# A change to a kernel

A Trainium2 kernel in raw Bass. Each change is traced through the code before it is run; then its result is given, and at the end why.

## The inputs

From the reference program:

~~~python
D_MODEL = 1024
BATCH = 1
SEQ = 1024
DEPTH = 1
DEC_BATCH = 8
DEC_SEQ = 16
PAST_LEN = 256
CHUNK = 64
N_HEADS_A = 16
HEAD_DIM = 64
D_ATT = N_HEADS_A * HEAD_DIM
D_RNN = D_MODEL
N_RNN_BLOCKS = 16
RNN_BLOCK = D_RNN // N_RNN_BLOCKS
CONV_WIDTH = 4
RGLRU_C = 8.0
N_GROUPS = 4
EXPERTS_PER_GROUP = 8
N_EXPERTS = N_GROUPS * EXPERTS_PER_GROUP
TOP_K = 2
D_EXPERT = 512
Q_BLOCK = 128
MOE_BLOCK = 128
FORGET_BIAS_INIT = 2.0
EPS = 1e-6
D_IN = 3 * D_ATT + N_HEADS_A + 2 * D_RNN
SPLITS = [D_ATT, 2 * D_ATT, 3 * D_ATT, 3 * D_ATT + N_HEADS_A, 3 * D_ATT + N_HEADS_A + D_RNN]
kernel_name = 'fox_rglru_hmoe_stream_step'
~~~

The reference program's inputs, by name, type and shape:

~~~text
x_prompt: float32 [1, 1024, 1024]
x_sample: float32 [8, 16, 1024]
cache_k: float32 [1, 8, 256, 16, 64]
cache_v: float32 [1, 8, 256, 16, 64]
cache_logf: float32 [1, 8, 256, 16]
state_conv: float32 [1, 8, 3, 1024]
state_h: float32 [1, 8, 1024]
c_prompt: float32 [1, 1024]
c_sample: float32 [8, 1024]
w_mod: float32 [1, 1024, 6144]
b_mod: float32 [1, 6144]
norm1: float32 [1, 1024]
w_in: float32 [1, 1024, 5136]
b_f: float32 [1, 16]
conv_w: float32 [1, 4, 1024]
conv_b: float32 [1, 1024]
w_r: float32 [1, 16, 64, 64]
b_r: float32 [1, 1024]
w_i: float32 [1, 16, 64, 64]
b_i: float32 [1, 1024]
rglru_lambda: float32 [1, 1024]
w_gate: float32 [1, 1024, 2048]
b_gate: float32 [1, 2048]
w_pa: float32 [1, 1024, 1024]
w_pb: float32 [1, 1024, 1024]
w_out: float32 [1, 1024, 1024]
norm2: float32 [1, 1024]
w_rg: float32 [1, 1024, 4]
b_rg: float32 [1, 4]
w_re: float32 [1, 1024, 32]
b_re: float32 [1, 32]
w1: float32 [1, 32, 1024, 512]
w3: float32 [1, 32, 1024, 512]
w2: float32 [1, 32, 512, 1024]
norm_f: float32 [1024]
~~~

## The kernel

This version passes the check below. Parts that the changes do not touch are left out, as marked.

~~~python
from contextlib import ExitStack
import concourse.bass as bass
from concourse import mybir
from concourse.alu_op_type import AluOpType as ALU
F32 = mybir.dt.float32
I32 = mybir.dt.int32
U32 = mybir.dt.uint32
F32R = mybir.dt.float32r
ACT = mybir.ActivationFunctionType
AX_X = mybir.AxisListType.X
P = 128
D = 1024
CH = D // P
SEQ = 1024
DB, DS = 8, 16
SMP = DB * DS
TOK = SEQ + SMP
# ... lines 18 to 26 left out
NE = GR * EG
# ... lines 28 to 39 left out
        self.eng, self.sem, self.base, self.n = eng, sem, 0, 0
# ... lines 41 to 47 left out
def trunk(nc, a, o):
    (y_p, y_s, k_p, v_p, lf_p, cv_p, h_p, k_s, v_s, lf_s, cv_s, h_s) = o
    with ExitStack() as ctx:
        sems = {}
        def sem(name):
            if name not in sems:
                sems[name] = nc.alloc_semaphore(name=name)
            return sems[name]
# ... lines 56 to 62 left out
        def sb(name, shape, dt=F32):
            t = ctx.enter_context(nc.sbuf_tensor(name, shape, dt))
            at[name] = nc.sbuf_base - 4 * shape[1] if dt == F32 and len(shape) == 2 else None
            return t
# ... lines 67 to 70 left out
        WR = sb("weights", [P, 8192])
# ... lines 72 to 95 left out
        ident = sb("ident", [P, P])
# ... lines 97 to 102 left out
        qTs = sb("qTs", [P, CH, SMP])
# ... lines 104 to 111 left out
        h2_d = dram("h2_d", [TOK, D])
# ... lines 113 to 115 left out
        PS = ctx.enter_context(nc.psum_tensor("PS", [P, 8, 512], F32))
        def banks(b, n, parts=P):
            return PS[0:parts, b:b + n, :].rearrange("p b n -> p (b n)")
# ... lines 119 to 288 left out
        OVER = float(4 * TOK)
        rt = taken(kTs.rearrange("p c n -> p (c n)"))
        g8, gm, em = (rt(NT, 8) for _ in range(3))
        gi, ei = (rt(2, 8).bitcast(U32) for _ in range(2))
        gif, eid = rt(2), rt(2, 2)
        lge, em32, pen = (rt(2, NE) for _ in range(3))
        rj = rt(NT, 2)
        V = rt(2, NT, 2)
# ... lines 297 to 302 stand in the diff
        OS = [rt(2, 2, NE) for _ in range(2)]
        rke = rt(2, NE)
        rt = taken(mixtmp)
        OPall = rt(2 * NT, P)
        OP = [[rt(P) for _ in range(2)] for _ in range(2)]
        Mrun = rt(2, NE)
        msk, qj, sj, slj, roj = (rt(2 * NT) for _ in range(5))
        rt = taken(mixtmp)
        ex, cmpb = rt(2 * NT, NE), rt(MORE, NE)[0:1]
        cmp9, cmp8 = rt(NE, 8), rt(2 * NT, 8)
        tot, nb, endb, startb = (rt(NE) for _ in range(4))
        mf = rt(MORE)[0:1]
        selv = view(mixtmp, 2 * NT * P, 2, 2 * NT)
        wts = sb("wts", [P, 2, NT])
        slots = sb("slots", [P, 2 * NE], U32)
        dest, rows = slots[:, 0:NE], slots[:, NE:2 * NE]
        meta = sb("meta", [1, MORE + 1], I32)
# ... lines 320 to 324 left out
        ewl = [part(f"ew_lo{u}", n, UNIT * k, 4, 512) for u, (n, _, k) in enumerate(raw_at)]
        ewh = [part(f"ew_hi{u}", n, UNIT * k, 4, 512) for u, (n, k) in enumerate(hi_at)]
        xg = [view(WR, D * j, D) for j in range(2)]
        xTh, xTl = part("xT_hi", "weights", D * 2, CH, P), part("xT_lo", "weights", D * 3, CH, P)
        yo = [view(WR, D * (4 + j), D) for j in range(2)]
# ... lines 330 to 335 stand in the diff
            if s == 0 and u < 4:
                return u, 0
            if s == NE - 1 and u >= 4:
                return u, NE - 1
            w = (u + 4) % NU
            return w, (s - 1 if w >= 4 else s + 1 if w in (2, 3) else s)
        def hidden_at(s):
            return (xTh[:, 0:DE // P, :], xTl[:, 0:DE // P, :]) if isinstance(s, int) and s == NE - 1 else (hhTh, hhTl)
# ... lines 344 to 347 left out
        x2_ps, first_ps = [banks(2 * j, 2) for j in range(3)], banks(6, 2)
# ... lines 349 to 358 left out
        copy, tt, ts, stt = nc.vector.tensor_copy, nc.vector.tensor_tensor, nc.vector.tensor_scalar, nc.vector.scalar_tensor_tensor
        act, mm, tr = nc.scalar.activation, nc.tensor.matmul, nc.tensor.transpose
        def lo_of(eng, lo, x, hi):
            return eng.tensor_tensor(lo, x, hi.bitcast(F32), ALU.subtract)
# ... lines 363 to 374 left out
        with nc.Block() as block:
# ... lines 376 to 453 left out
            def _(e):
# ... lines 455 to 463 left out
                for q in range(4):
                    rows_ = slice(32 * q, 32 * q + 32)
                    e.tensor_copy(fold[rows_, :], ident[rows_, 32 * q:32 * q + NC_]).then_inc(sem("fold"), 1)
# ... lines 467 to 475 left out
                for n in range(2):
                    for k in range(4 - 2 * n):
                        e.wait_ge(sem("wv_hi"), n * 4 + k + 1)
                        lo_of(e, wvl[n][:, 2 * k:2 * k + 2, :], wv[n][:, 2 * k:2 * k + 2, :], wvh[n][:, 2 * k:2 * k + 2, :]).then_inc(sem("wv_loP"), 1)
                e.wait_ge(sem("qk_hi"), 1)
                lo_of(e, wql, wq, wqh).then_inc(sem("qk_lo"), 1)
            @block.scalar
            def _(e):
# ... lines 484 to 494 left out
                def put_x(t):
                    e.wait_ge(sem("xn_T"), t + 1)
                    act(xT[:, :, t * P:(t + 1) * P], banks(turn_bank[t], 2).rearrange("p (c n) -> p c n", c=CH), ACT.Copy).then_inc(sem("xc_A"), 1)
# ... lines 498 to 504 left out
                def split_v(n, k):
                    e.wait_ge(sem(f"wv_in{n}{k}"), 16)
                    act(wvh[n][:, 2 * k:2 * k + 2, :], wv[n][:, 2 * k:2 * k + 2, :], ACT.Copy).then_inc(sem("wv_hi"), 1)
                def put_v(q):
                    n, t = divmod(q, NT)
                    e.wait_ge(sem("v_mm"), q + 1)
                    act(vtok[:, t, 512 * n:512 * (n + 1)], PS[:, v_bank(q), :], ACT.Copy).then_inc(sem("v_evA"), 1)
# ... lines 512 to 539 left out
                act(hTh[:, :, SEQ:TOK], h_samp.rearrange("p (c n) -> p c n", c=CH), ACT.Copy).then_inc(sem("h_hi"), 1)
# ... lines 541 to 543 left out
                act(wfh, wf, ACT.Copy).then_inc(sem("wf_hi"), 1)
# ... lines 545 to 563 left out
                for q in range(NT + 1, 2 * NT, 2):
                    put_v(q)
                    if q == NT + 3:
                        e.wait_ge(sem("w0_in"), 32)
                        act(wqh, wq, ACT.Copy).then_inc(sem("w0_hi"), 1)
                        e.wait_ge(sem("lf"), 1)
                        act(wkh, wk, ACT.Copy).then_inc(sem("w0_hi"), 1)
                    if q == NT + 5:
                        e.wait_ge(sem("clf_ps"), 1)
                        act(Fs[:, :, 0:PAST], banks(4, 4, H).rearrange("p (b n) -> p b n", b=DB), ACT.Copy).then_inc(sem("Fs_old"), 1)
                for n in range(G3):
                    e.wait_ge(sem("q0_mm"), n + 1)
                    act(qb[0][:, n * NG:(n + 1) * NG], PS[:, 4 + n, 0:NG], ACT.Copy, scale=-(HD ** -0.5)).then_inc(sem("q0_ev"), 1)
                e.wait_ge(sem("wq_in"), 16)
                act(wqh, wq, ACT.Copy).then_inc(sem("qk_hi"), 1)
            @block.vector
            def _(e):
# ... lines 581 to 586 left out
                ts(col[:, 2 * CH:], PS[:, 6, CH * NC_ + 2 * CH:CH * NC_ + 3 * CH], 1.0, None, ALU.add).then_inc(sem("col"), 1)
                nc.vector.memset(onesw, 1.0).then_inc(sem("onesw"), 1)
                def norm_tile(t):
# ... lines 590 to 592 left out
                    ts(xt[t], xt[t], rst1[:, t:t + 1], None, ALU.mult).then_inc(sem("xn_made"), 1)
                def put_x(t):
                    e.wait_ge(sem("xn_T"), t + 1)
                    copy(xT[:, :, t * P:(t + 1) * P], banks(turn_bank[t], 2).rearrange("p (c n) -> p c n", c=CH)).then_inc(sem("xc_D"), 1)
# ... lines 597 to 599 left out
                def scale_shift(m):
                    e.wait_ge(sem("col"), 2)
                    e.wait_ge(sem("mod_col"), m + 1)
                    for c in (2 * m, 2 * m + 1):
                        at_ = 256 + 2 * NC_ * c
                        ts(A1[:, c, :], PS[:, 6, at_ + NC_:at_ + 2 * NC_], col[:, 2 * CH + c:2 * CH + c + 1], col[:, c:c + 1], ALU.add, ALU.mult).then_inc(sem("ab"), 1)
                        ts(B1[:, c, :], PS[:, 6, at_:at_ + NC_], col[:, CH + c:CH + c + 1], None, ALU.add).then_inc(sem("ab"), 1)
                def put_h(k):
# ... lines 608 to 615 left out
                    ts(full, xT[:, c, cols], A1[:, c, 0:1], B1[:, c, 0:1], ALU.mult, ALU.add).then_inc(sem("h_f"), 1)
                    e.wait_ge(sem("h_f"), k + 1)
                    e.wait_ge(sem("h_hi"), k + 1)
                    lo_of(nc.vector, hTl[:, c, cols], full, hTh[:, c, cols]).then_inc(sem("h_lo"), 1)
                def split_v(n, k):
                    e.wait_ge(sem("wv_hi"), n * 4 + k + 1)
                    lo_of(nc.vector, wvl[n][:, 2 * k:2 * k + 2, :], wv[n][:, 2 * k:2 * k + 2, :], wvh[n][:, 2 * k:2 * k + 2, :]).then_inc(sem("wv_loD"), 1)
# ... lines 623 to 664 left out
                tt(h_samp4, banks(6, 2).rearrange("p (c b t) -> p c b t", c=CH, b=DB), by_batch(A1), ALU.mult).then_inc(sem("h_s"), 1)
# ... lines 666 to 669 left out
                lo_of(nc.vector, hTl[:, :, SEQ:TOK], h_samp.rearrange("p (c n) -> p c n", c=CH), hTh[:, :, SEQ:TOK]).then_inc(sem("h_lo"), 1)
                put_v(7)
                e.wait_ge(sem("wf_hi"), 1)
                lo_of(nc.vector, wfl, wf, wfh).then_inc(sem("wf_lo"), 1)
# ... lines 674 to 679 left out
                ts(lf, fz, 0.0, None, ALU.min).then_inc(sem("lf0"), 1)
# ... lines 681 to 690 left out
                ts(sp4, pT[:, :, R_LAM], -1.0, 0.0, ALU.mult, ALU.max).then_inc(sem("spd"), 1)
# ... lines 692 to 694 left out
                ts(sp8[:], sp4, -8.0, None, ALU.mult).then_inc(sem("spd"), 1)
                e.wait_ge(sem("spd"), 3)
                ts(sp4, sp4, 4.0, None, ALU.mult).then_inc(sem("sp4"), 1)
                put_v(NT + 4)
                e.wait_ge(sem("w0_hi"), 1)
                lo_of(nc.vector, wql, wq, wqh).then_inc(sem("w0_lo"), 1)
                e.wait_ge(sem("w0_hi"), 2)
                lo_of(nc.vector, wkl, wk, wkh).then_inc(sem("w0_lo"), 1)
# ... lines 703 to 713 left out
            def _(e):
# ... lines 715 to 719 left out
                tr(PS[:, 6, CH * NC_:CH * NC_ + 3 * CH], prm, ident[0:3 * CH, 0:3 * CH]).then_inc(sem("cT_ps"), 1)
# ... lines 721 to 914 left out
        with nc.Block() as block:
            @block.sync
            def _(e):
# ... lines 918 to 1019 left out
                def panels(m):
                    for k, (s, off) in enumerate((("xb_mm", W_X), ("gb_mm", W_G))):
                        if m is not None:
                            e.wait_ge(sem(s), m * 3)
                        e.dma_start(wx[k], w_in[:, :, bass.ds((0 if m is None else m) * P + off, P)]).then_inc(sem(f"wx_in{k}"), 16)
                def blocks(i, j):
                    e.wait_ge(sem(f"ri_done{j}"), i)
                    for k, nm in enumerate(("w_r", "w_i")):
                        for q in range(2):
                            e.dma_start(bw[j][q * HD:(q + 1) * HD, k, q * HD:(q + 1) * HD],
                                        a[nm][0, bass.ds((i * 2 + j) * 2 + q, 1)].rearrange("a c d -> (a c) d")).then_inc(sem(f"bw_in{j}"), 16)
# ... lines 1031 to 1100 left out
            def _(e):
                def split_qk(p, keys):
                    e.wait_ge(sem("qk_hi"), p * 2 + keys - 1)
                    lo_of(e, wkl if keys else wql, wk if keys else wq, wkh if keys else wqh).then_inc(sem("qk_lo"), 1)
# ... lines 1105 to 1188 left out
            def _(e):
# ... lines 1190 to 1263 left out
                def put_probs(b, g):
                    e.wait_ge(sem("s_tp"), 2 * b + g + 1)
                    act(PTs[b % 2][:, g, :, :], PS[:, 6, 0:3 * P].rearrange("p (k n) -> p k n", k=3), ACT.Copy).then_inc(sem("s_ptA"), 1)
                def put_values(b):
                    e.wait_ge(sem("spv"), b + 1)
                    act(osb[b % 2].rearrange("p g n -> p (g n)"), PS[:, 7, 0:256], ACT.Copy).then_inc(sem("o_ev"), 1)
                def put_o(b):
                    e.wait_ge(sem("ot2_mm"), b + 1)
                    act(oas[0:HD, :, b * DS:(b + 1) * DS], PS[0:HD, 7, 256:512].rearrange("p (c n) -> p c n", c=CH)[:, :, 0:DS], ACT.Copy).then_inc(sem("so_A"), 1)
# ... lines 1273 to 1302 left out
                def split_x(k, m):
                    e.wait_ge(sem(f"wx_in{k}"), m * 16 + 16)
                    act(wxh[k], wx[k], ACT.Copy).then_inc(sem(f"wx_hi{k}"), 1)
# ... lines 1306 to 1309 left out
                def gates(i, j):
                    m = i * 2 + j
                    e.wait_ge(sem("scan"), m)
                    for n in range(G3):
# ... lines 1314 to 1318 left out
                        act(rr[:, cols], PS[:, b, 0:NG], ACT.Sigmoid, bias=pT[:, bass.ds(m, 1), R_BR]).then_inc(sem("sig"), 1)
                        act(ii[:, cols], PS[:, b + 1, 0:NG], ACT.Sigmoid, bias=pT[:, bass.ds(m, 1), R_BI]).then_inc(sem("sig"), 1)
# ... lines 1321 to 1323 left out
                    act(Rr, rr, ACT.Exp, scale=sp8[:, bass.ds(m, 1)]).then_inc(sem("decay"), 1)
# ... lines 1325 to 1327 left out
                    act(rr, rr, ACT.Tanh, scale=sp4[:, bass.ds(m, 1)]).then_inc(sem("tanh"), 1)
                    e.wait_ge(sem("tanh"), m + 1)
                    act(rr, rr, ACT.Sqrt).then_inc(sem("root"), 1)
                def split_m(k):
                    e.wait_ge(sem(f"wm_in{mix_slot[k]}"), mix_turn[k] * 16 + 16)
                    act(wmh[mix_slot[k]], wm[mix_slot[k]], ACT.Copy).then_inc(sem(f"wm_hi{mix_slot[k]}"), 1)
                def step(new, old, more=True):
                    if new:
# ... lines 1336 to 1339 left out
                        for n in range(G3):
                            e.wait_ge(sem("xb_mm"), m * 3 + n + 1)
                            if n < 2:
                                act(xbuf[j][:, 3 + n * NG:3 + (n + 1) * NG], PS[:, n, 0:NG], ACT.Copy).then_inc(sem(f"xb_ev{j}"), 1)
                            else:
                                act(xbuf[j][:, 3 + n * NG:3 + SEQ], PS[:, n, 0:SEQ - n * NG], ACT.Copy).then_inc(sem(f"xb_ev{j}"), 1)
                                act(xbs[j][:, :, 3:3 + DS], PS[:, n, SEQ - n * NG:NG].rearrange("p (b t) -> p b t", b=DB), ACT.Copy).then_inc(sem(f"xb_ev{j}"), 1)
# ... lines 1347 to 1380 left out
                def split_oa(n):
# ... lines 1382 to 1384 left out
                    for c in range(0, CH, 2):
                        act(oah[:, c:c + 2, :], oa[:, c:c + 2, :], ACT.Copy).then_inc(sem("oa_hi"), 1)
                def split_ob(n):
# ... lines 1388 to 1392 left out
                    for c in range(0, CH, 2):
                        act(obh[:, c:c + 2, :], obT[:, c:c + 2, n * NG:(n + 1) * NG], ACT.Copy).then_inc(sem("ob_hi"), 1)
# ... lines 1395 to 1413 left out
                act(hrow, banks(6, 2, 36), ACT.Copy).then_inc(sem("hrow"), 1)
# ... lines 1415 to 1421 left out
                for k in range(2 * LEAD, len(mix_order)):
# ... lines 1423 to 1431 left out
                    if k in wo_first:
# ... lines 1433 to 1436 left out
                        act(woh[0][:, c:c + 2, :], wo[0][:, c:c + 2, :], ACT.Copy).then_inc(sem("wo0_hi"), 1)
                    if k in mt_first:
# ... lines 1439 to 1441 left out
                        act(mth[j], mt[j], ACT.Copy).then_inc(sem("mt_first_hi"), 1)
                e.wait_ge(sem("hc_out"), 64)
            @block.vector
            def _(e):
# ... lines 1446 to 1473 left out
                def norm(g, hh):
# ... lines 1475 to 1479 left out
                    ts(row, row, rl[:, u:u + 1], None, ALU.mult).then_inc(sem(f"norm{hh}"), 1)
# ... lines 1481 to 1543 left out
                def put_keys(b):
                    e.wait_ge(sem("kc_ps"), 2 * b + 2)
                    copy(kcT[b % 2][:, 4:8, 0:PAST], banks(2, 2).rearrange("p (c n) -> p c n", c=4)).then_inc(sem("kc_D"), 1)
# ... lines 1547 to 1558 left out
                def norm(b, g):
# ... lines 1560 to 1563 left out
                    ts(sS[b % 2][:, g, :], sS[b % 2][:, g, :], rl[:, q:q + 1], None, ALU.mult).then_inc(sem("s_pn"), 1)
# ... lines 1565 to 1604 left out
                def recur(i, j):
# ... lines 1606 to 1624 left out
                    copy(hc[:, bass.ds(m, 1), 0:1], hb[:, SEQ - 1:SEQ].rearrange("p (a n) -> p a n", a=1)).then_inc(sem("h_cp"), 1)
                    copy(hc[:, bass.ds(m, 1), 1:9], hb[:, SEQ:TOK].rearrange("p (a b t) -> p a b t", a=1, b=DB)[:, :, :, DS - 1]).then_inc(sem("h_cp"), 1)
                    e.wait_ge(sem(f"gb_ev{j}"), i * 3 + 3)
                    e.wait_ge(sem("scan"), m + 1)
                    tt(obT[:, bass.ds(m, 1), :], hb.rearrange("p (a n) -> p a n", a=1), gel[j].rearrange("p (a n) -> p a n", a=1), ALU.mult).then_inc(sem(f"y_made{j}"), 1)
# ... lines 1630 to 1641 left out
                def split_m(k):
                    e.wait_ge(sem(f"wm_hi{mix_slot[k]}"), mix_turn[k] + 1)
                    lo_of(nc.vector, wml[mix_slot[k]], wm[mix_slot[k]], wmh[mix_slot[k]]).then_inc(sem(f"wm_lo{mix_slot[k]}"), 1)
# ... lines 1645 to 1657 left out
                def split_oa(n):
                    for c in range(0, CH, 2):
                        e.wait_ge(sem("oa_hi"), n * 4 + c // 2 + 1)
                        lo_of(nc.vector, oal[:, c:c + 2, :], oa[:, c:c + 2, :], oah[:, c:c + 2, :]).then_inc(sem("oa_lo"), 1)
                def split_ob(n):
                    cols = slice(n * NG, (n + 1) * NG)
                    for c in range(0, CH, 2):
                        e.wait_ge(sem("ob_hi"), n * 4 + c // 2 + 1)
                        lo_of(nc.vector, obl[:, c:c + 2, cols], obT[:, c:c + 2, cols], obh[:, c:c + 2, :]).then_inc(sem("ob_lo"), 1)
# ... lines 1667 to 1675 left out
                for k in range(2 * LEAD, len(mix_order)):
# ... lines 1677 to 1685 left out
                    if k in wo_first:
                        c = wo_first[k]
                        e.wait_ge(sem("wo0_hi"), c // 2 + 1)
                        lo_of(nc.vector, wol[0][:, c:c + 2, :], wo[0][:, c:c + 2, :], woh[0][:, c:c + 2, :]).then_inc(sem("wo0_lo"), 1)
                    if k in mt_first:
                        e.wait_ge(sem("mt_first_hi"), mt_first[k] + 1)
                        lo_of(nc.vector, mtl[mt_first[k]], mt[mt_first[k]], mth[mt_first[k]]).then_inc(sem("mt_first_lo"), 1)
# ... lines 1693 to 1696 left out
            def _(e):
# ... lines 1698 to 1830 left out
                def turn_sample_probs(b, g):
# ... lines 1832 to 1836 left out
                    tr(PS[0:DS, 6, 2 * P:3 * P], sS[b % 2][:, g, PAST:LK], ident[:]).then_inc(sem("s_tp"), 1)
# ... lines 1838 to 1956 left out
        with nc.Block() as block:
            @block.sync
            def _(e):
                def rows_in(j, at):
                    e.dma_start(xo[j], cut(xp[bass.ds(at, P), :], xo[j])).then_inc(sem(f"xo_in{j}"), 16)
# ... lines 1962 to 1981 left out
                def load_units(ex_id, s, units):
                    for u in units:
                        w, n = place(u, s)
                        if not isinstance(n, int) or n:
                            e.wait_ge(sem(f"e_mm{w}"), n)
# ... lines 1987 to 1990 left out
                for b in range(DB):
                    e.dma_start(G2[1][b * DS:(b + 1) * DS], spread(mod_d[b + 1:b + 2, bass.ds(5 * D, D)], DS)).then_inc(sem("g2_in"), 16)
                e.wait_ge(sem("h2_made0"), PT_ // 2 + 2)
                load_units(slice(0, 1), 0, (2, 3))
                e.dma_start(G2[0], spread(mod_d[0:1, bass.ds(5 * D, D)])).then_inc(sem("g2_in"), 16)
# ... lines 1996 to 2004 left out
                with e.Fori(0, MORE) as i:
                    with e.If(i < more):
                        ex_id = e.value_load(meta[0:1, bass.ds(i, 1)], min_val=0, max_val=NE - 1)
                        load_units(bass.ds(ex_id, 1), i + NE, range(NU))
# ... lines 2009 to 2021 left out
            def _(e):
                def split_mt(j, n):
                    e.wait_ge(sem(f"mt_hi{j}"), n)
                    lo_of(e, mtl[j], mt[j], mth[j]).then_inc(sem(f"mt_lo{j}"), 1)
                e.iota(iotaf, [[1, P]], base=0, channel_multiplier=0, allow_small_or_imprecise_dtypes=True).then_inc(sem("iotas"), 1)
                e.iota(grp.rearrange("p (g x) -> p g x", g=GR), [[1, GR], [0, EG]], base=0, channel_multiplier=0, allow_small_or_imprecise_dtypes=True).then_inc(sem("iotas"), 1)
                e.iota(thr, [[P, 9]], base=0, channel_multiplier=0, allow_small_or_imprecise_dtypes=True).then_inc(sem("iotas"), 1)
# ... lines 2029 to 2034 stand in the diff
                    e.wait_ge(sem(f"x1_made{j}"), n + 1)
                    if n:
                        e.wait_ge(sem(f"ht_mm{j}"), n)
                        e.wait_ge(sem(f"h2_out{j}"), n * 16)
                    if t < LAST:
                        e.tensor_tensor(cut(h2[j], A2[0]), cut(x1b[:, t, :], A2[0]), A2[0], ALU.mult).then_inc(sem(f"pre{j}"), 1)
                    else:
                        e.tensor_tensor(half_of(h2[j], 0), half_of(x1b[:, t, :], 0), half_of(A2[1], 0)[:, 0, :], ALU.mult).then_inc(sem(f"pre{j}"), 1)
# ... lines 2043 to 2050 stand in the diff
                                         bounds_check=2 * TOK - 1, oob_is_err=False).then_inc(sem("yx_out" if s == NE - 1 else f"y_out{s % 2}"), 16)
                e.wait_ge(sem("h2_out0"), 16 * (PT_ // 2 + 1))
                e.wait_ge(sem("h2_out1"), 16 * (PT_ // 2))
# ... lines 2054 to 2064 stand in the diff
                scatter(NE - 1)
                count = e.alloc_register("count3")
                more = e.value_load(meta[0:1, MORE:MORE + 1], min_val=0, max_val=MORE - 1)
                with e.Fori(0, MORE) as i:
                    with e.If(i < more):
                        e.wait_ge(sem("tx_mm"), i + NE)
# ... lines 2071 to 2073 left out
                        e.indirect_dma_start(out=xg[0], out_offset=None, in_=h2_d, in_offset=bass.IndirectOffsetOnAxis(ap=gidx[:], axis=0),
                                             bounds_check=TOK - 1, oob_is_err=False).then_inc(sem("xgx_in"), 16)
# ... lines 2076 to 2078 left out
                        e.indirect_dma_start(out=y2_d, out_offset=bass.IndirectOffsetOnAxis(ap=didx[:], axis=0), in_=yo[0], in_offset=None,
                                             bounds_check=2 * TOK - 1, oob_is_err=False).then_inc(sem("yx_out"), 16)
# ... lines 2081 to 2088 left out
            def _(e):
                def split_mt(j, n):
                    e.wait_ge(sem(f"mt{j}"), n * 16)
                    act(mth[j], mt[j], ACT.Copy).then_inc(sem(f"mt_hi{j}"), 1)
                e.wait_ge(sem("wo1_in"), 16)
                for c in range(0, CH, 2):
                    act(woh[1][:, c:c + 2, :], wo[1][:, c:c + 2, :], ACT.Copy).then_inc(sem("wo_hi"), 1)
# ... lines 2096 to 2109 left out
                def send(t):
                    j, n = t % 2, t // 2
                    e.wait_ge(sem(f"h2_made{j}"), n + 1 + (t == LAST))
                    e.dma_start(h2_d[t * P:(t + 1) * P, :], h2[j]).then_inc(sem(f"h2_out{j}"), 16)
                def put_h2(t):
# ... lines 2115 to 2118 left out
                    if t == LAST:
                        act(h2T[j][:, 0:4, :], PS[:, 4, :].rearrange("p (c n) -> p c n", c=4), ACT.Copy).then_inc(sem(f"ht_D{j}"), 1)
                        e.wait_ge(sem(f"ht_mm{j}"), n + 2)
                    act(h2T[j][:, 4:8, :], PS[:, 5, :].rearrange("p (c n) -> p c n", c=4), ACT.Copy).then_inc(sem(f"ht_A{j}"), 1)
# ... lines 2123 to 2136 left out
                def split(u, s):
                    w, n = place(u, s)
                    e.wait_ge(sem(f"eu_in{w}"), n * 16 + 16)
                    if not isinstance(n, int) or n:
                        e.wait_ge(sem(f"e_mm{w}"), n)
                    act(ewh[w], ew[w], ACT.Copy).then_inc(sem(f"eu_hi{w}"), 1)
                def first_x(k):
                    e.wait_ge(sem("tx_mm" if k else "tx_half"), 1)
# ... lines 2145 to 2151 stand in the diff
                    if not isinstance(s, int) or s:
                        e.wait_ge(sem("eh"), s)
                    act(hs, PS[:, 2, :], ACT.Silu).then_inc(sem("silu"), 1)
                def put_h(s):
                    e.wait_ge(sem("eh_T"), s + 1)
                    act(hidden_at(s)[0], PS[:, 4, :].rearrange("p (c n) -> p c n", c=DE // P), ACT.Copy).then_inc(sem("hhT_A"), 1)
                def put_y(s, k):
                    j = s % 2 if isinstance(s, int) else 0
                    if k == 0 and not isinstance(s, int):
# ... lines 2161 to 2163 left out
                    w, n = place(5, s)
                    e.wait_ge(sem(f"e_mm{w}"), n + 1)
                    act(yo[j][:, 512 * k:512 * (k + 1)], PS[:, 5 + k, :], ACT.Copy).then_inc(sem("yo_A"), 1)
# ... lines 2167 to 2215 left out
                def first(t):
# ... lines 2217 to 2219 left out
                    act(first_ps, y01[0][t], ACT.Copy, scale=wts[:, 0, t:t + 1]).then_inc(sem("y0w"), 1)
# ... lines 2221 to 2239 left out
            def _(e):
                for c in range(0, CH, 2):
                    e.wait_ge(sem("wo_hi"), c // 2 + 1)
                    lo_of(nc.vector, wol[1][:, c:c + 2, :], wo[1][:, c:c + 2, :], woh[1][:, c:c + 2, :]).then_inc(sem("wo_lo"), 1)
# ... lines 2244 to 2330 left out
                def rank(t):
# ... lines 2332 to 2337 left out
                    for k in range(2):
                        ts(OP[t % 2][k], iotaf, rj[:, t, k:k + 1], None, ALU.is_equal).then_inc(sem("OP"), 1)
                e.wait_ge(sem("iotas"), 6)
# ... lines 2341 to 2352 left out
                ts(bias_b, ssq_a, 1.0 / D, eps, ALU.mult, ALU.add).then_inc(sem("bias_b"), 1)
# ... lines 2354 to 2358 left out
                choose(LAST - 1)
                choose(LAST)
                rank(LAST - 1)
                rank(LAST)
                e.wait_ge(sem("tab_mm"), NT)
# ... lines 2364 to 2372 stand in the diff
                    step(nc.vector.reciprocal(pg, pg))
                    e.wait_ge(sem("eexp"), 1)
                    step(ts(den, ed, 1.0, None, ALU.add))
                    step(nc.vector.reciprocal(den, den))
                    step(tt(wts[:, 0, :], pg, den, ALU.mult))
# ... lines 2378 to 2388 left out
                def place_rows():
# ... lines 2390 to 2392 left out
                    step(stt(out=slj, in0=qj, scalar=float(NE - 1), in1=sj, op0=ALU.add, op1=ALU.add))
# ... lines 2394 to 2403 left out
                def split(u, s):
                    w, n = place(u, s)
                    e.wait_ge(sem(f"eu_hi{w}"), n + 1)
                    lo_of(nc.vector, ewl[w], ew[w], ewh[w]).then_inc(sem(f"eu_lo{w}"), 1)
                def first_x(k):
                    e.wait_ge(sem("xT_A" if k else "xT_Ah"), 1)
                    lo_of(nc.vector, xTl[:, 4 * k:4 * k + 4, :], PS[:, k, :].rearrange("p (c n) -> p c n", c=4), xTh[:, 4 * k:4 * k + 4, :]).then_inc(sem("xT_D" if k else "xT_Dh"), 1)
                def put_x(s):
                    e.wait_ge(sem("xT_A"), s + 1)
                    lo_of(nc.vector, xTl, banks(0, 2).rearrange("p (c n) -> p c n", c=CH), xTh).then_inc(sem("xT_D"), 1)
                def gated(s):
                    w, n = place(3, s)
                    e.wait_ge(sem(f"e_mm{w}"), n + 1)
                    e.wait_ge(sem("silu"), s + 1)
                    if not isinstance(s, int) or s:
                        e.wait_ge(sem("eh_T"), s)
                    tt(hh_, hs, PS[:, 3, :], ALU.mult).then_inc(sem("eh"), 1)
                def put_h(s):
                    e.wait_ge(sem("hhT_A"), s + 1)
                    hi, lo = hidden_at(s)
                    lo_of(nc.vector, lo, PS[:, 4, :].rearrange("p (c n) -> p c n", c=DE // P), hi).then_inc(sem("hhT_D"), 1)
                def last_y():
                    w, n = place(5, NE - 1)
# ... lines 2427 to 2432 stand in the diff
                first_x(1)
                split(2, 0)
                split(3, 0)
# ... lines 2436 to 2441 stand in the diff
                        split(0, s + 1)
# ... lines 2443 to 2450 stand in the diff
                        split(3, s + 1)
                    else:
                        split(4, s)
                        put_h(s)
# ... lines 2455 to 2461 left out
                with e.Fori(0, MORE) as i:
                    with e.If(i < more):
                        s = i + NE
                        so.turn(i, 3)
                        so.did(ts(slotv, slotv, 1.0, None, ALU.add))
                        so.wait()
                        so.did(ts(msk, slj, slotv[:, 0:1], None, ALU.is_equal))
# ... lines 2469 to 2474 left out
                        ts(gidx[:], PS[:, 7, 129:130], OVER, None, ALU.add).then_inc(sem("gidx"), 1)
                        ts(didx[:], PS[:, 7, 128:129], OVER, None, ALU.add).then_inc(sem("gidx"), 1)
# ... lines 2477 to 2508 left out
            def _(e):
# ... lines 2510 to 2532 left out
                def route(t):
# ... lines 2534 to 2539 left out
                    for c in range(CH):
                        if c % 4 == 0:
                            e.wait_ge(sem(f"ht_A{j}" if c else f"ht_D{j}"), n + 1)
                        last = mm(logits_of(t), h2T[j][:, c, :], wr[:, c, :], start=c == 0, stop=c == CH - 1)
                    last.then_inc(sem(f"lg_mm{j}"), 1)
                def rank(t):
                    if t:
# ... lines 2547 to 2550 left out
                        mm(ranks_of(t), ones[:], Mrun[:, t % 2, :], start=True, stop=False)
                    e.wait_ge(sem("M"), t + 1)
                    mm(ranks_of(t), upper[:], M[:, t % 2, :], start=t == 0, stop=True).then_inc(sem("rank_mm"), 1)
                def table(t):
                    e.wait_ge(sem("OS"), t + 1)
                    e.wait_ge(sem("OP"), 2 * t + 2)
                    for k in range(2):
# ... lines 2558 to 2566 stand in the diff
                        if k:
                            last.then_inc(sem(f"out_mm{j}"), 1)
                turn_h2(0)
                for t in range(2, LAST):
                    j, n = t % 2, t // 2
# ... lines 2572 to 2574 left out
                    if t >= 3:
                        table(t - 3)
# ... lines 2577 to 2583 left out
                table(LAST - 3)
# ... lines 2585 to 2589 left out
                table(LAST - 2)
                route(LAST - 1)
                turn_h2(LAST)
                route(LAST)
                rank(LAST - 1)
                rank(LAST)
# ... lines 2596 to 2601 stand in the diff
                        e.wait_ge(sem(f"xg_in{j}"), s // 2 * 16 + 16)
                    else:
                        e.wait_ge(sem("xgx_in"), (s - (NE - 1)) * 16)
                    for c in range(CH):
                        last = tr(PS[:, c // 4, (c % 4) * P:(c % 4 + 1) * P], xg[j].rearrange("p (n c) -> p c n", c=CH)[:, c, :], ident[:])
                        if isinstance(s, int) and s == 0 and c == 3:
                            last.then_inc(sem("tx_half"), 1)
                    last.then_inc(sem("tx_mm"), 1)
                def unit(u, s, out, lh, ll, first, end):
                    w, n = place(u, s)
                    e.wait_ge(sem(f"eu_lo{w}"), n + 1)
                    for c in range(4):
                        mm(out, lh(c), ewl[w][:, c, :], start=first and c == 0, stop=False)
                        mm(out, ll(c), ewh[w][:, c, :], start=False, stop=False)
                        last = mm(out, lh(c), ewh[w][:, c, :], start=False, stop=end and c == 3)
                    last.then_inc(sem(f"e_mm{w}"), 1)
                def gate_up(s):
                    for u in range(4):
                        if isinstance(s, int) and s == 0 and u == 0:
                            e.wait_ge(sem("xT_Ah"), 1)
                            e.wait_ge(sem("xT_Dh"), 1)
                        elif u == (1 if isinstance(s, int) and s == 0 else 0):
                            e.wait_ge(sem("xT_A"), s + 1)
                            e.wait_ge(sem("xT_D"), s + 1)
                        unit(u, s, PS[:, 2 + u // 2, :], lambda c: xTh[:, 4 * (u % 2) + c, :], lambda c: xTl[:, 4 * (u % 2) + c, :], u % 2 == 0, u % 2 == 1)
                def turn_hidden(s):
                    e.wait_ge(sem("eh"), s + 1)
                    for c in range(DE // P):
                        last = tr(PS[:, 4, c * P:(c + 1) * P], hh_.rearrange("p (n c) -> p c n", c=DE // P)[:, c, :], ident[:])
                    last.then_inc(sem("eh_T"), 1)
                def down(s, units=(4, 5)):
                    hi, lo = hidden_at(s)
                    if 4 in units:
                        e.wait_ge(sem("hhT_A"), s + 1)
                        e.wait_ge(sem("hhT_D"), s + 1)
                        if not isinstance(s, int) or s:
                            e.wait_ge(sem("yo_A"), s * 2)
                    for u in units:
                        w, n = place(u, s)
                        e.wait_ge(sem(f"eu_lo{w}"), n + 1)
                        for q in range(4):
                            c, k, out = 2 * (u - 4) + q // 2, q % 2, PS[:, 5 + q % 2, :]
                            mm(out, hi[:, c, :], ewl[w][:, q, :], start=c == 0, stop=False)
                            mm(out, lo[:, c, :], ewh[w][:, q, :], start=False, stop=False)
                            last = mm(out, hi[:, c, :], ewh[w][:, q, :], start=False, stop=c == 3)
                        last.then_inc(sem(f"e_mm{w}"), 1)
                turn_rows(0, 0)
# ... lines 2649 to 2655 stand in the diff
                        down(s - 1, (4,))
                    turn_hidden(s)
                down(NE - 2, (5,))
                down(NE - 1)
                more = e.value_load(meta[0:1, MORE:MORE + 1], min_val=0, max_val=MORE - 1)
                with e.Fori(0, MORE) as i:
                    with e.If(i < more):
                        e.wait_ge(sem("OPx"), i + 1)
                        for q in range(2 * NT):
                            last = mm(PS[:, 7, 128:130], OPall[:, q, :], selv[:, :, q], start=q == 0, stop=q == 2 * NT - 1)
                        last.then_inc(sem("tabx_mm"), 1)
                        turn_rows(0, i + NE)
# ... lines 2668 to 2670 left out
                def residual(i):
# ... lines 2672 to 2674 left out
                    for k in range(2):
                        mm(x2_of(t)[:, 512 * k:512 * (k + 1)], ident[:], x1b[:, t, 512 * k:512 * (k + 1)], start=True, stop=False)
# ... lines 2677 to 2709 left out
~~~

## The check

Each version is built for the chip and then run in the instruction-level simulator with its race detector on. The run must end, and the outputs must be finite and agree with the reference within bounds. A version can fail by a data race, a semaphore race, a deadlock, NaN or inf, wrong values, a read of memory that it has not written, or a refusal by the build. The simulator fills memory that was never written with NaN and refuses most reads of bytes that still belong to an earlier tile. The race detector takes semaphore waits and drains, with what follows from them, as order. Queue order serves between TensorE's matmuls and transposes, except in the row-tile case below; on another engine it does not order a compute instruction's write after an earlier compute instruction's read, whatever the distance. It also counts as data races, when nothing orders them, two engines on one PSUM bank and 32-partition quadrant, reads included; two matmuls from different row tiles of one tiling mode into one bank and quadrant; and two Pool instructions in which different Q7 cores both read or both write the same 16 partitions, the cores being counted from each operand's start partition. A wait on an engine's compute instruction covers its earlier compute instructions. Most reads of SBUF or PSUM bytes last written under another tensor's name are refused, padding included.

## Change 1, to the kernel above

~~~diff
--- before.py
+++ after.py
@@ -297,6 +297,7 @@
         oh4, ed, den, pg = rt(NT, GR), rt(NT), rt(NT), rt(NT)
         iotaf, grp, thr = rt(P), rt(NE), rt(9)
         slotv = rt(1)
+        rowsf, quarter = rt(NE), rt(1)
         rt = taken(qTs[:].rearrange("p c n -> p (c n)"))
         E = rt(NT, 2, NE)
         M = rt(2, NE)
@@ -330,6 +331,10 @@
         hs, hh_ = view(WR, D * 6, DE), view(WR, D * 6 + DE, DE)
         hhTh, hhTl = part("hhT_hi", "weights", D * 7, DE // P, P), part("hhT_lo", "weights", D * 7 + DE, DE // P, P)
         gidx, didx = (sb(name, [P, 1], U32) for name in ("gidx", "didx"))
+        QUARTERED = 5
+        rows4 = sb("rows4", [P, NE, 4], U32)[:]
+        xg4 = [v.rearrange("p (g j c) -> p g c j", g=4, c=CH) for v in xg]
+        xT_f = qTs[:].rearrange("p c n -> p (c n)")
         def place(u, s):
             if not isinstance(s, int):
                 return u, s
@@ -2029,6 +2034,10 @@
                 for r in range(2):
                     e.iota(V[:, r], [[P, NT], [TOK * (1 - r), 2]], base=-4 * TOK, channel_multiplier=1, allow_small_or_imprecise_dtypes=True).then_inc(sem("iotas"), 1)
                 e.memset(g8, -BIG).then_inc(sem("iotas"), 1)
+                e.wait_ge(sem("iotas"), 6)
+                for q in range(4):
+                    e.memset(quarter[32 * q:32 * q + 32, :], float(q)).then_inc(sem("quarter"), 1)
+                e.wait_ge(sem("quarter"), 4)
                 e.wait_ge(sem("a2"), 2)
                 for t in range(NT):
                     j, n = t % 2, t // 2
@@ -2043,8 +2052,17 @@
                     if t + 2 < NT:
                         split_mt(j, n + 1)
                 def gather(s):
-                    e.indirect_dma_start(out=xg[s % 2], out_offset=None, in_=h2_d, in_offset=bass.IndirectOffsetOnAxis(ap=rows[:, s:s + 1], axis=0),
-                                         bounds_check=TOK - 1, oob_is_err=False).then_inc(sem(f"xg_in{s % 2}"), 16)
+                    if s < QUARTERED:
+                        e.indirect_dma_start(out=xg[s % 2], out_offset=None, in_=h2_d, in_offset=bass.IndirectOffsetOnAxis(ap=rows[:, s:s + 1], axis=0),
+                                             bounds_check=TOK - 1, oob_is_err=False).then_inc(sem(f"xg_in{s % 2}"), 16)
+                        return
+                    for g in range(4):
+                        e.indirect_dma_start(out=xg[s % 2][:, 256 * g:256 * (g + 1)], out_offset=None, in_=h2_d.rearrange("t (a n) -> (t a) n", a=4),
+                                             in_offset=bass.IndirectOffsetOnAxis(ap=rows4[:, s, g:g + 1], axis=0),
+                                             bounds_check=4 * TOK - 1, oob_is_err=False).then_inc(sem(f"xg_in{s % 2}"), 16)
+                def put_x(s):
+                    e.wait_ge(sem("xT_A"), s + 1)
+                    lo_of(e, xTl, xT_f.rearrange("p (c n) -> p c n", c=CH), xTh).then_inc(sem("xT_D"), 1)
                 def scatter(s):
                     e.wait_ge(sem("yo_A"), 2 * s + 2)
                     e.indirect_dma_start(out=y2_d, out_offset=bass.IndirectOffsetOnAxis(ap=dest[:, s:s + 1], axis=0), in_=yo[s % 2], in_offset=None,
@@ -2054,11 +2072,15 @@
                 e.wait_ge(sem("table"), 1)
                 gather(0)
                 gather(1)
-                e.wait_ge(sem("table"), 3)
+                e.wait_ge(sem("table"), 4)
+                e.wait_ge(sem("tx_mm"), 1)
+                gather(2)
                 for s in range(NE):
-                    if s + 2 < NE:
-                        e.wait_ge(sem("tx_mm"), s + 1)
-                        gather(s + 2)
+                    if s + 3 < NE:
+                        e.wait_ge(sem("tx_mm"), s + 2)
+                        gather(s + 3)
+                    if QUARTERED <= s + 1 < NE:
+                        put_x(s + 1)
                     if s >= 2:
                         scatter(s - 2)
                 scatter(NE - 2)
@@ -2145,7 +2167,12 @@
                     act(xTh[:, 4 * k:4 * k + 4, :], PS[:, k, :].rearrange("p (c n) -> p c n", c=4), ACT.Copy).then_inc(sem("xT_A" if k else "xT_Ah"), 1)
                 def put_x(s):
                     e.wait_ge(sem("tx_mm"), s + 1)
-                    act(xTh, banks(0, 2).rearrange("p (c n) -> p c n", c=CH), ACT.Copy).then_inc(sem("xT_A"), 1)
+                    turned_ = banks(0, 2)
+                    if isinstance(s, int) and s >= QUARTERED:
+                        w, n = place(3, s - 1)
+                        e.wait_ge(sem(f"e_mm{w}"), n + 1)
+                        turned_ = xT_f
+                    act(xTh, turned_.rearrange("p (c n) -> p c n", c=CH), ACT.Copy).then_inc(sem("xT_A"), 1)
                 def silu(s):
                     w, n = place(1, s)
                     e.wait_ge(sem(f"e_mm{w}"), n + 1)
@@ -2364,9 +2391,13 @@
                 ts(rows[:, 0:2], PS[:, 7, 64 + NE:64 + NE + 2], OVER, float(TOK - 1), ALU.add, ALU.min).then_inc(sem("table"), 1)
                 ts(rows[:, 2:], PS[:, 7, 64 + NE + 2:64 + 2 * NE], OVER, None, ALU.add).then_inc(sem("table"), 1)
                 ts(dest, PS[:, 7, 64:64 + NE], OVER, None, ALU.add).then_inc(sem("table"), 1)
+                ts(rowsf, PS[:, 7, 64 + NE:64 + 2 * NE], OVER, None, ALU.add).then_inc(sem("rowsf"), 1)
                 st.wait()
                 tt(oh4, g8[:, :, 0:GR], bc(gm[:, :, 0], NT, GR), ALU.subtract).then_inc(sem("gd"), 1)
                 tt(ed, em[:, :, 1], em[:, :, 0], ALU.subtract).then_inc(sem("edd"), 1)
+                e.wait_ge(sem("quarter"), 4)
+                e.wait_ge(sem("rows4_mm"), 1)
+                ts(rows4, PS[:, 7, 128:128 + 4 * NE].rearrange("p (g e) -> p e g", g=4), 4.0, quarter, ALU.mult, ALU.add).then_inc(sem("table"), 1)
                 def weigh():
                     e.wait_ge(sem("gexp"), 1)
                     step(nc.vector.reduce_sum(pg, oh4, AX_X))
@@ -2427,6 +2458,12 @@
                     e.wait_ge(sem(f"y_out{(NE - 1) % 2}"), (NE - 1) // 2 * 16)
                     e.wait_ge(sem(f"e_mm{w}"), n + 1)
                     copy(yo[(NE - 1) % 2][:, 512:], PS[:, 6, :]).then_inc(sem("yo_A"), 1)
+                def turn_rows(s):
+                    j = s % 2
+                    e.wait_ge(sem(f"xg_in{j}"), 64 * (s // 2 + 1) - 48 * ((QUARTERED - j + 1) // 2))
+                    e.wait_ge(sem("xT_A"), s)
+                    e.wait_ge(sem("xT_D"), s)
+                    nc.vector.transpose(out=xT_f.rearrange("p (c g n) -> p g c n", c=CH, g=4), in_=xg4[j]).then_inc(sem("tx_mm"), 1)
                 split(0, 0)
                 split(1, 0)
                 first_x(0)
@@ -2436,6 +2473,9 @@
                 for s in range(NE):
                     if s:
                         put_h(s - 1)
+                    if QUARTERED <= s + 1 < NE:
+                        turn_rows(s + 1)
+                    if s:
                         split(4, s - 1)
                         split(5, s - 1)
                     if s + 1 < NE:
@@ -2443,8 +2483,9 @@
                     if s == 0:
                         split(1, 1)
                     gated(s)
+                    if s + 1 < QUARTERED:
+                        put_x(s + 1)
                     if s + 1 < NE:
-                        put_x(s + 1)
                         if s:
                             split(1, s + 1)
                         split(2, s + 1)
@@ -2558,9 +2599,14 @@
                         last = mm(PS[:, 7, 64:64 + 2 * NE], OP[t % 2][k], OS[t % 2][:, k].rearrange("p r e -> p (r e)"), start=t == 0 and k == 0, stop=t == LAST and k == 1)
                     last.then_inc(sem("tab_mm"), 1)
                 def total():
-                    e.wait_ge(sem("table"), 3)
+                    e.wait_ge(sem("rowsf"), 1)
                     e.wait_ge(sem("Mrun"), NT)
                     mm(PS[:, 7, 0:NE], ones[:], Mrun[:, NT % 2, :], start=True, stop=True).then_inc(sem("total_mm"), 1)
+                def quarters():
+                    for g in range(4):
+                        for q in range(4):
+                            last = mm(PS[32 * q:32 * q + 32, 7, 128 + NE * g:128 + NE * (g + 1)], ident[:, 32 * g:32 * g + 32], rowsf, start=True, stop=True)
+                    last.then_inc(sem("rows4_mm"), 1)
                 for j in range(2):
                     for k in range(2):
                         last = half(j, k, j == 0)
@@ -2596,6 +2642,7 @@
                 table(LAST - 1)
                 table(LAST)
                 total()
+                quarters()
                 keep_on(4)
                 def turn_rows(j, s):
                     if isinstance(s, int):
@@ -2649,7 +2696,8 @@
                 for s in range(NE):
                     gate_up(s)
                     if s + 1 < NE:
-                        turn_rows((s + 1) % 2, s + 1)
+                        if s + 1 < QUARTERED:
+                            turn_rows((s + 1) % 2, s + 1)
                         if s:
                             down(s - 1)
                     else:
~~~

### Trace

1. Hunks in order.
   - Allocation: `rowsf` (32) and `quarter` (1) are taken from kTs.
   - Buffers: `rows4` [P,32,4] U32 is new, `xg4` views xg, `xT_f` views all of qTs, and QUARTERED = 5.
   - Pool: waits `iotas` 6, then does four memsets of `quarter` (semaphore `quarter`).
   - Pool gather: from s=5 it is four quarter-row gathers, each +16 on `xg_in{j}`. A Pool `put_x` writes xTl and increments `xT_D`.
   - Pool loop: gathers run three ahead, `table` is awaited at 4, and `put_x(s+1)` is added.
   - ACT `put_x`: from s=5 it reads xT_f and waits `e_mm`.
   - Vector: `rowsf` and `rows4` are written. `turn_rows` transposes xg into xT_f (+1 `tx_mm`). Its own `put_x` stays only for s+1<5.
   - PE: `total` waits `rowsf`, `quarters` writes bank 7 columns 128:256, and `turn_rows` stays only for s+1<5.

2. Space in kTs. g8, gm, em take 216; gi and ei 32; gif and eid 6; lge, em32, pen 192; rj 18; V 36; oh4 36; ed, den, pg 27; iotaf, grp, thr 169; slotv 1. That is 733 words, and 766 with the new 33. The declaration of kTs is left out. If it matches qTs (8*128 = 1024 words), they fit. `rows4` adds 512 bytes per partition. The SBUF total cannot be formed.

3. Is `quarter` safe on Pool? The memsets start at partitions 0, 32, 64 and 96, so their cores, counted from each start, differ from those of the full-width iotas. `e.wait_ge(sem("iotas"), 6)` covers three iotas, two V iotas and the g8 memset, six in all. The four memsets touch disjoint partitions, and `quarter` 4 is awaited before further Pool work. This closes.

4. `quarters`: lhsT is `ident[:, 32g:32g+32]` (K=128, M=32) and rhs is rowsf [128,32]. Partition 32q+m of block g receives rowsf[32g+m, e]. The output starts at 0/32/64/96, which are legal column tiles. The row tile is always 0, so no two row tiles meet in a bank. Each output has start=True and is a single product. Clearing bits on bank 7 does not hurt `total`, whose single matmul is already complete as a group. PE reads rowsf after `total` waited `rowsf` 1.

5. Bank 7 between PE and Vector. `total` used to wait `table` 3 and now waits `rowsf` 1. The rowsf op is the last of the four Vector reads of bank 7 in this group, and a wait on it covers the earlier ones. Could Vector read the total (columns 0:32) while `quarters` is writing? The total's reader is not printed. The code between the table reads and the rows4 op shows no `total_mm` wait, and Vector waits `rows4_mm` before the rows4 op. A later total read in Vector's program follows that wait. `keep_on(4)` is left out, so its bank is not known here.

6. rows4 values: `ts(rows4, ..., 4.0, quarter, ALU.mult, ALU.add)` gives rows4[32q+m, e, g] = 4*row(32g+m) + q. The input is PSUM, with one immediate and one [P,1] pointer scalar. An empty slot holds 4*TOK = 4608, so the index is at least 18432, above `4 * TOK - 1` = 4607, and is dropped. Values are small integers, exact in fp32. Rows dropped this way keep older bytes of xg. Gathers 0 and 1 fill both buffers, because `rows[:, 0:2]` is clamped to TOK-1. No unwritten bytes are read.

7. Layout. Quarter gather g puts h2[row(32g+m), 256q+x] at xg[32q+m, 256g+x]. `xg4` splits x = 8j+c. VectorE's transpose works in 32x32 blocks, as the Trainium skill's VectorE page says, so xT_f[32q+j, c, g, m] = h2[row(32g+m), 256q+8j+c]. The PE form gives [n, c, token] = h2[token, 8n+c]. With n = 32q+j, 8n+c = 256q+8j+c, the same value. Both operands have shape [128,4,8,32] with three free dims and 4-byte elements in SBUF. Whether the builder takes the multi-dim transpose form is something the Trainium skill does not say.

8. `xg_in` counts: s=5, j=1 gives 64*3 - 48*2 = 96, which is 16+16+64. s=6, j=0 gives 64*4 - 48*3 = 112, which is 48+64. s=31 gives 64*16 - 96 = 928 = 32 + 14*64. Could a later gather fill an earlier wait? gather(7) waits `tx_mm` 6, raised by the transpose of 5 after its own wait. No.

9. `tx_mm` changes producer at its sixth increment. Vector's turn 5 waits `xT_A` 5; ACT's put_x(4) had waited `tx_mm` 5. PE's five increments are therefore ordered first. In the MORE loop PE increments again, after gate_up(31) waited `xT_A` 32, which follows Vector's last one. `xT_D` likewise: Pool's sixth comes after `xT_A` 6, after turn 5, which waited `xT_D` 5.

10. Reuse of xTh. PE's old turn of s+1 sat behind gate_up(s), and that order is gone. ACT now waits place(3, s-1): for s=5, w=(3+4)%6=1, n=4, so `e_mm1` 5. Slot 1 is used once at s=0 and once per later s, so 5 means gate_up(4) has finished. Pool's write to xTl waits `xT_A` s+1 and inherits this. xT_f is rewritten only after `xT_A` s and `xT_D` s, so both readers of s-1 have finished. For turn 5 those semaphores belong to the older PSUM route, and nothing has read xT_f yet.

11. qTs also holds E (576), M (64), OS (256) and rke (64), 960 words, which xT_f overwrites at turn 5. PE's reads of OS end before `tab_mm` NT. Vector's own accesses before its fifth `xT_D` increment are covered by its wait on `xT_D` 5. Could `place_rows` read E after turn 5? Its body and its call are left out. The printed lines show only qj, sj and slj, which lie in mixtmp. This remains unseen.

12. Deadlock, middle trip s=10. Vector turn 11 needs gather(11), issued by Pool at trip 8 after `tx_mm` 10. It needs put_x(10) on ACT, after gate_up(9), and on Pool at trip 9, behind gather(12), which waits `tx_mm` 11 (turn 10). Pool scatter(7), in trip 9, comes after put_x(10). Earlier scatters wait `yo_A`, which ACT raises when it has copied finished down projections. First trips: gather(2) waits `tx_mm` 1 and gather(3) waits 2, both by PE. Last: at trip 30 Pool does put_x(31), and trip 31 does only scatter(29). No cycle appears. ACT's loop order is left out. It must place put_h(s-1) before put_x(s+1), since Vector's turn now sits behind its `put_h(s - 1)`; nothing printed contradicts this.

13. The four partial gathers write disjoint 256-column slices under one semaphore whose full sum is awaited. h2_d is complete, since `h2_out0` and `h2_out1` are awaited before gather(0). PSUM banks 0 and 1 lose their users after s=4, and the extra loop's PE turn follows gate_up(31).

14. Weighing. No certain fault was found. Layout, counts, producer hand-over and xTh reuse all close. The riskiest new access is the transpose into qTs, closed for its new readers by `e.wait_ge(sem("xT_A"), s)` and `e.wait_ge(sem("xT_D"), s)`. The residual risk is a late hidden read of E, the ACT order, or the operand form of the transpose. The forecast is a pass.

Verdict before the run: it passes the check (chance of passing: 71 in 100).

### Result

The version passed the check. It also gave the right result on a Trainium2 chip.

## Why change 1 passed

A near version deadlocked:

~~~text
DeadlockException: Deadlock detected!
simulate(): machine quiescent with 40 timeline(s) still parked — deadlock:
  core 0 I-13977: parked on SemWait { wait: SyncWait { sync_type: semaphore, id: 118, ant_name: Some("e_mm2"), wait_mode: sem_ge_imm, wait_value: Some(5), wait_reg: None }, receive_overhead_ns: 0 }
  core 0 I-14518: parked on SemWait { wait: SyncWait { sync_type: semaphore, id: 169, ant_name: Some("tx_mm"), wait_mode: sem_ge_imm, wait_value: Some(6), wait_reg: None }, receive_overhead_ns: 8 }
[cut]
~~~

From that version to this one:

~~~diff
--- before.py
+++ after.py
@@ -2461,5 +2461,5 @@
                 def turn_rows(s):
                     j = s % 2
-                    e.wait_ge(sem(f"xg_in{j}"), 16 * (QUARTERED - j + 1) // 2 + 64 * (s // 2 - (QUARTERED - j + 1) // 2 + 1))
+                    e.wait_ge(sem(f"xg_in{j}"), 64 * (s // 2 + 1) - 48 * ((QUARTERED - j + 1) // 2))
                     e.wait_ge(sem("xT_A"), s)
                     e.wait_ge(sem("xT_D"), s)
~~~

The easiest place to break is the Vector wait for the first quartered gather. Before s=5, buffer 1 received whole gathers 1 and 3 (16 each). Gather 5 adds four times 16, so `xg_in1` stands at 96. The passing line `64 * (s // 2 + 1) - 48 * ((QUARTERED - j + 1) // 2)` gives 192 - 96 = 96.

The near version wrote `16 * (QUARTERED - j + 1) // 2`. Python multiplies first: 16*5//2 = 40, not 32. With the other term, 64, the wait asks for 104. The next addition to that semaphore is gather(7), which waits `tx_mm` 6, and only the blocked transpose raises that. For j=0, 16*6//2 = 48 is the same either way.

The message fits. One timeline is parked on `tx_mm` at 6. Another is parked on `e_mm2` at 5: Vector stands in `turn_rows(5)` before `split(4, s - 1)`, so unit 4 of s=3 has no low part and `down` cannot give `e_mm2` its fifth increment. The waiter is likely the load of unit 4 for s=4, which place puts at slot 2, n=5. The `xg_in1` wait itself is not among the printed lines, but the two versions differ only in that wait's value, and 104 is 8 more than can be posted before it.

The rule comes from the code: a wait must not exceed what can be posted before it.

The trace in hindsight. The forecast was right. Step 8 decided it: "s=5, j=1 gives 64*3 - 48*2 = 96, which is 16+16+64". Recounted, that holds, as do 112 at s=6 and 928 at s=31. Step 12 adds the gather and transpose cycle that would close if the count were too high. One remark in step 3 is false: the memset that starts at partition 0 uses cores 0 and 1 for partitions 0 to 31, as the full-width iotas do, so only the memsets at 32, 64 and 96 change cores. The `iotas` wait orders all four, so the step's conclusion stands. Steps 2, 5, 11 and 12 rested partly on left-out lines: the size of kTs, the bank of `keep_on`, the body and call of `place_rows`, and ACT's loop order. The pass settles that the build takes the transpose's operand form and the allocation, and that no deadlock or reported race arises. The chip's right result supports the 32x32 block layout of step 7.

To carry over. When a change makes some iterations post a different number of increments on a shared semaphore, evaluate the wait formula with Python's own precedence at the first changed iteration of each parity, and compare it with the increments that can be posted before that wait.
